# A change to a kernel

A Trainium2 kernel in Tile. Each change is traced through the code before it is run; then its result is given, and at the end why.

## The inputs

From the reference program:

~~~python
D_MODEL = 1024
BATCH = 1
SEQ = 1024
DEPTH = 2
DEC_BATCH = 8
DEC_SEQ = 8
PAST_LEN = 2048
PAGE_SIZE = 128
N_EVEN = (DEPTH + 1) // 2
N_ODD = DEPTH // 2
CHUNK = 128
A_GROUPS = 4
A_GD = 128
A_WIDTH = A_GROUPS * A_GD
POOL_WINDOWS = (2, 4, 8, 16)
B_GD = 128
B_WIDTH = len(POOL_WINDOWS) * B_GD
POOL_CTX = max(POOL_WINDOWS) - 1
AB_IN = 2 * A_WIDTH + B_WIDTH
AB_OUT = A_WIDTH + B_WIDTH
N_HEADS = 16
N_KV = 4
HEAD_DIM = 64
GQA = N_HEADS // N_KV
WINDOW = 128
ROT_DIM = HEAD_DIM // 4
ROPE_THETA = 500000.0
QKV_OUT = (N_HEADS + 2 * N_KV) * HEAD_DIM
N_MEM = 256
MEM_HEADS = 4
MEM_HD = 128
MEM_WIDTH = MEM_HEADS * MEM_HD
D_FF = 2816
CONV_W = 3
EPS = 1e-6
kernel_name = "hybrid_gmlp_pool_swa_mem_convffn_step"
~~~

The reference program's inputs, by name, type and shape:

~~~text
x_prompt: float32 [1, 1024, 1024]
x_sample: float32 [8, 8, 1024]
cache_pool: float32 [1, 8, 15, 512]
cache_swa_k: float32 [1, 8, 128, 4, 64]
cache_swa_v: float32 [1, 8, 128, 4, 64]
cache_mem_k: float32 [2, 8, 256, 4, 128]
cache_mem_v: float32 [2, 8, 256, 4, 128]
cache_ffn_conv: float32 [2, 8, 2, 2816]
mem_prompt: float32 [1, 256, 1024]
ln_mix: float32 [2, 1024]
ln_mem: float32 [2, 1024]
ln_memkv: float32 [2, 1024]
ln_ffn: float32 [2, 1024]
ab_w_in: float32 [1, 1024, 1536]
ab_v_gain: float32 [1, 512]
ab_w_s: float32 [1, 4, 128, 128]
ab_b_s: float32 [1, 4, 128]
ab_pool_w: float32 [1, 4, 128, 128]
ab_pool_scale: float32 [1, 512]
ab_w_out: float32 [1, 1024, 1024]
c_w_qkv: float32 [1, 1024, 1536]
c_q_gain: float32 [1, 64]
c_k_gain: float32 [1, 64]
c_sinks: float32 [1, 16]
c_w_o: float32 [1, 1024, 1024]
m_w_q: float32 [2, 1024, 512]
m_w_kv: float32 [2, 1024, 1024]
m_q_gain: float32 [2, 128]
m_k_gain: float32 [2, 128]
m_w_o: float32 [2, 512, 1024]
f_w_up: float32 [2, 1024, 5632]
f_conv_w: float32 [2, 3, 2816]
f_conv_b: float32 [2, 2816]
f_w_down: float32 [2, 2816, 1024]
~~~

## The kernel

This version passes the check below. Parts that the changes do not touch are left out, as marked.

~~~python
from contextlib import ExitStack
import numpy as np
import concourse.bass as bass
import concourse.tile as tile
from concourse import mybir
from concourse._compat import with_exitstack
F32 = mybir.dt.float32
F32R = mybir.dt.float32r
AF = mybir.ActivationFunctionType
ALU = mybir.AluOpType
AX = mybir.AxisListType
PSUM = bass.MemoryType.PSUM
EPS = 1e-6
D = 1024
KB = 8
DFF = 2816
HB = 22
CHS = [(0, 384), (384, 384), (768, 320)]
NT = 9
NEG = -1.0e30
C_ID = 0
# ... lines 22 to 31 stand in the diff
    p = np.arange(128)
    c[:, C_ID:C_ID + 128] = np.eye(128)
    s = np.arange(256)[None, :]
# ... lines 35 to 42 left out
    for t in range(NT):
        pos = (t * 128 + p if t < 8 else 2048 + p % 8).astype(np.float32)
        ang = pos[:, None] * inv[None, :].astype(np.float32)
        co, si = np.cos(ang), np.sin(ang)
# ... lines 47 to 61 left out
):
    nc = tc.nc
    V, S, P, T = nc.vector, nc.scalar, nc.gpsimd, nc.tensor
    mm = T.matmul
    def pool(name, bufs=1, **kw):
        return tc.tile_pool(name=name, bufs=bufs, reuse_waits="tile", **kw)
    cp = ctx.enter_context(pool("const"))
# ... lines 69 to 74 left out
    def f(ap):
        return ap.bitcast(F32)
    def psA():
        return pa.tile([128, 512], F32, tag="a", name="psa")
    def psB():
        return pb.tile([128, 512], F32, tag="b", name="psb")
    def stage():
        return wp.tile([128, 1024], F32, tag="st", name="st", bufs=3)
    def wtile():
        return wp.tile([128, 2, 1024], F32R, tag="w", name="w", bufs=5)
    def tmp():
# ... lines 86 to 93 stand in the diff
    epst = cp.tile([128, 1], F32, name="epst")
    V.memset(epst, EPS)
    mhalf = cp.tile([128, 8], F32, name="mhalf")
    V.memset(mhalf, -0.5)
    def tr(out, in_, rows=128):
        T.transpose(out, in_, ident[:rows, :rows])
    xh = [xp.tile([128, KB, n], F32R, name=f"xh{c}") for c, (_, n) in enumerate(CHS)]
    xl = [xp.tile([128, KB, n], F32R, name=f"xl{c}") for c, (_, n) in enumerate(CHS)]
    st = stage()
# ... lines 103 to 109 left out
    for src, n in vec_rows:
# ... lines 111 to 117 left out
    ps = psB()
# ... lines 119 to 124 left out
    g_mem = [vec[:, 16 + 8 * l:24 + 8 * l] for l in range(2)]
    g_memkv = [vec[:, 32 + 8 * l:40 + 8 * l] for l in range(2)]
    g_ffn = [vec[:, 48 + 8 * l:56 + 8 * l] for l in range(2)]
# ... lines 128 to 140 stand in the diff
        m = 1024 // k
        nc.sync.dma_start(out=st.rearrange("p (k m) -> p k m", k=k),
                          in_=src[:, c0:c0 + m].rearrange("(k p) m -> p k m", p=128))
        w = split_w(st, (k, m), gain)
        return w.rearrange("p s (k m) -> p s k m", k=k)
    def load_rows(src, r, c0, gain=None):
# ... lines 147 to 167 stand in the diff
        mm(out, lhsT=al, rhs=bh, start=False, stop=last)
    def proj_fm(w, c):
        n = CHS[c][1]
        ps = psA()
        for k in range(KB):
            mm3(ps[:, :n], w[:, 0, k, :], w[:, 1, k, :], xh[c][:, k, :], xl[c][:, k, :], k == 0, k == KB - 1)
# ... lines 174 to 186 stand in the diff
        acc[c] = tp.tile([128, CHS[c][1]], F32, tag=f"acc{c}", name=f"acc{c}")
# ... lines 188 to 194 stand in the diff
        else:
            sq = tmp()
            S.activation(sq[:, :n], src, AF.Square)
            E = P if m % 2 else V
            E.tensor_tensor(out=acc[c], in0=acc[c], in1=sq[:, :n], op=ALU.add)
# ... lines 200 to 202 left out
        V.tensor_tensor(out=t1, in0=ps[:, :n], in1=f(xh[c][:, m, :]), op=ALU.add)
        P.tensor_tensor(out=t1, in0=t1, in1=f(xl[c][:, m, :]), op=ALU.add)
# ... lines 205 to 209 left out
        P.tensor_tensor(out=out, in0=ms[:in_.shape[0], :w], in1=mhalf[:in_.shape[0], :w], op=ALU.pow)
    def norm_fm(c, pl):
        n = CHS[c][1]
        ps = psB()
# ... lines 214 to 221 left out
        ps = psB()
# ... lines 223 to 226 left out
    def split_act(pl, src_n, src, tag="s3"):
        t = pl.tile([128, 2, 384], F32R, tag=tag, name=tag)
        S.activation(t[:, 0, :src_n], src, AF.Copy)
        V.tensor_tensor(out=t[:, 1, :src_n], in0=src, in1=f(t[:, 0, :src_n]), op=ALU.subtract)
        return t
    def load_x(t, ip, ring):
        c, o, w = tile_of(t)
        st = ring[:, 1024 * (t % 4):1024 * (t % 4) + 1024]
# ... lines 235 to 255 left out
    def mix0():
        w_in = ab_w_in[0]
        with ExitStack() as es:
# ... lines 259 to 276 left out
            def prep():
# ... lines 278 to 284 left out
                ps = psB()
                for g in range(4):
                    tr(ps[:, 128 * g:128 * g + 120], st[:120, 128 * g:128 * g + 128], 120)
                V.tensor_copy(cpt[:, :, 0:120], ps.rearrange("p (g r) -> p g r", g=4)[:, :, 0:120])
            def prep_gate():
# ... lines 290 to 296 stand in the diff
                V.tensor_copy(wst.rearrange("p g i -> p (g i)"), ps)
                V.memset(bd, 0.0)
                for n in range(8):
                    nc.sync.dma_start(out=bd[8 * n:8 * n + 8, :, 8 * n:8 * n + 8], in_=wst[0:8, :, 0:8])
                nc.sync.dma_start(out=bsb, in_=ab_b_s[0].partition_broadcast(128))
                nc.sync.dma_start(out=vgb, in_=ab_v_gain[0].partition_broadcast(128))
            def windows(g):
# ... lines 304 to 306 left out
                for i in range(g + 1):
                    k = 1 << i
                    lo = 2 * k - 1
                    nx = wk.tile([128, 1224], F32, tag="ws", name="ws", bufs=2)
                    E = V if i % 2 else P
# ... lines 312 to 314 left out
                po = wk.tile([128, 1224], F32, tag="ws", name="ws", bufs=2)
# ... lines 316 to 424 left out
            src = lambda k, c: (u32 if k < 4 else b32)[:, k % 4, CHS[c][0]:CHS[c][0] + CHS[c][1]]
# ... lines 426 to 430 left out
    def out_proj(src, loader, sp, order):
        ws = {}
        for g, c in order:
# ... lines 434 to 437 left out
            for k in range(KB):
                s3 = split_act(sp, n, src(k, c))
                for i in range(2):
                    w = ws[g][i]
                    mm3(pss[i][:, :n], w[:, 0, k, :], w[:, 1, k, :], s3[:, 0, :n], s3[:, 1, :n], k == 0, k == KB - 1)
                if k == KB - 1:
# ... lines 444 to 464 stand in the diff
        src = cache_ffn_conv[l].rearrange("n r d -> (n r) d")
        ps = psB()
        for q in range(3):
            st = stage()
            nw = 1024 if q < 2 else 768
            nc.sync.dma_start(out=st[:16, :nw], in_=src[:, 1024 * q:1024 * q + nw])
            for k in range(nw // 128):
                hb = 8 * q + k
# ... lines 473 to 475 left out
    def mem(l):
        sc = 128.0 ** -0.5
        with ExitStack() as es:
            bp = es.enter_context(pool(f"mem{l}"))
            t2 = es.enter_context(pool(f"mem{l}t2", 4))
# ... lines 481 to 484 left out
            with ExitStack() as e2:
# ... lines 486 to 509 left out
                for kv in range(2):
                    ws = [load_rows(m_w_kv[l], r, 512 * kv) for r in range(4)]
                    for i in range(2):
                        ps = psA()
                        for k in range(KB):
                            wt = ws[k // 2]
# ... lines 516 to 523 stand in the diff
                        else:
                            S.activation(vm[:, i, :], ps, AF.Copy, scale=rm[i])
                            nc.sync.dma_start(out=o_mem_v[l, 0, 128 * i:128 * i + 128].rearrange("m h d -> m (h d)"), in_=vm[:, i, :])
                for i, kn in enumerate(kns):
                    pt = psB().rearrange("p (h m) -> p h m", h=4)
# ... lines 529 to 531 left out
            s3p = es.enter_context(pool(f"mem{l}s3", 8))
            k4 = es.enter_context(pool(f"mem{l}k4", 4))
            qtp = es.enter_context(pool(f"mem{l}qt", 2))
            otf = bp.tile([128, 4, 1088], F32, name="otf")
            def k4t():
                return k4.tile([128, 1024], F32, tag="k4", name="k4")
            wq = [load_rows(m_w_q[l], r, 0, g_mem[l][:, 2 * r:2 * r + 2]) for r in range(4)]
            qn = {}
            qts = {}
            pts = {}
# ... lines 542 to 550 stand in the diff
                pt = psB().rearrange("p (h m) -> p h m", h=4)
                for h in range(4):
                    tr(pt[:, h, :w], q[:w, 128 * h:128 * h + 128], w)
                qt = qtp.tile([128, 4, 128], F32, tag="qt", name="qt")
                S.activation(qt[:, :, :w], pt[:, :, :w], AF.Copy, scale=mqg[l])
                qts[t] = qt
            def softmax(pss, nh, p4):
                mx = small()
# ... lines 559 to 562 left out
                nm = small()
                V.tensor_scalar(nm[:, :nh], mx[:, :nh], -sc, None, op0=ALU.mult)
                su = small()
# ... lines 566 to 584 left out
            def trp(t):
                c, o, w = tile_of(t)
                if o == 0:
                    pts[c] = [s3p.tile([128, 2, 384], F32, tag="s3", name="s3") for _ in range(4)]
                p4 = p4s.pop(t)
                for hh in range(2):
                    ps = psB().rearrange("p (h k m) -> p h k m", h=2, k=2)
                    for j in range(2):
                        for kb in range(2):
                            tr(ps[:, j, kb, :], p4[:, 2 * hh + j, 128 * kb:128 * kb + 128])
                    S.activation(pts[c][2 * hh][:, :, o:o + 128], ps[:, 0], AF.Copy)
                    V.tensor_copy(pts[c][2 * hh + 1][:, :, o:o + 128], ps[:, 1])
            def pv(c):
                o, n = CHS[c]
                n = min(n, 1024 - o)
                for h in range(4):
                    ps = psB()
                    for kb in range(2):
                        mm(ps[:, :n], lhsT=vm[:, kb, 128 * h:128 * h + 128], rhs=pts[c][h][:, kb, :n], start=(kb == 0), stop=(kb == 1))
                    S.activation(otf[:, h, o:o + n], ps[:, :n], AF.Copy)
# ... lines 605 to 611 left out
            def sample_parts(half):
# ... lines 613 to 615 left out
                def keys(j):
                    n = 4 * half + j
                    kn = stage()
# ... lines 619 to 621 left out
                    for kb in range(2):
                        pt = psB().rearrange("p (h m) -> p h m", h=4)
# ... lines 624 to 629 left out
                def score(j):
                    for h in range(4):
                        mm(ps[32 * j:32 * j + 32, 0:256], lhsT=qmv[:, j, h, :], rhs=ktn[j][:, h, :], start=(h == 0), stop=(h == 3))
                keys(0)
                yield
                for j in range(1, 4):
                    keys(j)
# ... lines 637 to 644 stand in the diff
                for kb in range(2):
                    tr(pt[:, 128 * kb:128 * kb + 128], p1[:, 0, 128 * kb:128 * kb + 128])
# ... lines 647 to 659 stand in the diff
                                in1=cst[:, C_HMASK:C_HMASK + 4].unsqueeze(2).to_broadcast([128, 4, 128]), op=ALU.mult)
                o1 = t2.tile([128, 512], F32, tag="t2", name="t2")
                V.tensor_reduce(out=o1[:, 0:128], in_=om.rearrange("p (h d) -> p d h", h=4), axis=AX.X, op=ALU.add)
                yield
                yield
                pt = psB()
                tr(pt[:, 0:128], o1[:, 0:128])
                o_ = 1024 + 32 * half
                V.tensor_copy(otf[:, :, o_:o_ + 32].rearrange("p h (n t) -> p h n t", t=8),
# ... lines 669 to 676 stand in the diff
                if i > 1:
                    trp(i - 2)
# ... lines 679 to 708 stand in the diff
                    for k in range(4):
                        mm3(ps[:, :n], w[:, 0, k, mo:mo + 128], w[:, 1, k, mo:mo + 128], sp[k][:, 0, :n], sp[k][:, 1, :n], k == 0, k == 3)
                    x_update(c, m, ps)
                    if c == 0 and m == 1:
                        trp(7)
                    elif c == 0 and m == 2:
# ... lines 715 to 722 stand in the diff
            hp = es.enter_context(pool(f"f{l}h", 9))
            gpp = es.enter_context(pool(f"f{l}g", 3))
            x32 = [bp.tile([128, KB, n], F32, name=f"x32_{c}") for c, (_, n) in enumerate(CHS)]
            gtail = bp.tile([128, HB, 18], F32, name="gtail")
# ... lines 727 to 729 left out
            hs = {}
            def gu(hb):
# ... lines 732 to 734 left out
                for c, (o, n) in enumerate(CHS):
# ... lines 736 to 766 left out
                                     cv[:, 258:338].rearrange("p (n r) -> p n r", r=10)[:, :, 0:8], AF.Gelu)
                    P.tensor_tensor(out=ge[:, :n], in0=ge[:, :n], in1=rv[c], op=ALU.mult)
# ... lines 769 to 795 stand in the diff
                    yt = stage()
                    for q in range(2):
                        ps = psB()
                        for k in range(4):
                            tr(ps[:w, 128 * k:128 * k + 128], x32[c][:, 4 * q + k, o:o + w])
                        if q:
                            S.activation(yt[:w, 512:1024], ps[:w], AF.Copy)
                        else:
                            V.tensor_copy(yt[:w, 0:512], ps[:w])
                    if t < 8:
                        nc.sync.dma_start(out=y_prompt[0, 128 * t:128 * t + 128, :], in_=yt)
                    else:
                        nc.sync.dma_start(out=y_sample.rearrange("n t d -> (n t) d"), in_=yt[:64])
            for i in range(HB // 2):
                gu(2 * i)
# ... lines 811 to 817 stand in the diff
                ot = stage()
                nw = 1024 if q < 2 else 768
                for qq in range(0, nw, 512):
                    w_ = min(512, nw - qq)
                    ps = psB()
# ... lines 823 to 829 left out
    def swa():
        sc = 64.0 ** -0.5
        with ExitStack() as es:
            bp = es.enter_context(pool("swa"))
            qo = bp.tile([128, 8, 1088], F32, name="qo")
            if True:
                t2 = es.enter_context(pool("swat2"))
# ... lines 837 to 839 left out
                def k4t():
                    return k4.tile([128, 1088], F32, tag="k4", name="k4")
                kt = kp.tile([128, 2, 1024], F32, name="kts")
# ... lines 843 to 851 stand in the diff
                V.tensor_scalar(nsnk, snk, -1.0, None, op0=ALU.mult)
                snks = bp.tile([128, 2], F32, name="snks")
                for n2 in range(2):
                    for g in range(2):
                        for j in range(4):
                            b = (n2 * 2 + g) * 32 + j * 8
                            for two in range(2):
                                h = (2 * g + two) * 4 + j
                                nc.sync.dma_start(out=snks[b:b + 8, two:two + 1], in_=c_sinks[0, h:h + 1].partition_broadcast(8))
                nsnks = bp.tile([128, 2], F32, name="nsnks")
                V.tensor_scalar(nsnks, snks, -1.0, None, op0=ALU.mult)
# ... lines 863 to 871 stand in the diff
                    rbv = rb[:w, :nh * 16].rearrange("p (h d) -> p h d", h=nh)
                    V.tensor_tensor(out=rav, in0=gv[:, :, 0:16], in1=co.unsqueeze(1).to_broadcast([w, nh, 16]), op=ALU.mult)
                    V.tensor_tensor(out=rbv[:, :, 0:8], in0=gv[:, :, 8:16], in1=si[:, 0:8].unsqueeze(1).to_broadcast([w, nh, 8]), op=ALU.mult)
                    V.tensor_tensor(out=rbv[:, :, 8:16], in0=gv[:, :, 0:8], in1=si[:, 8:16].unsqueeze(1).to_broadcast([w, nh, 8]), op=ALU.mult)
                    V.tensor_tensor(out=gv[:, :, 0:16], in0=rav, in1=rbv, op=ALU.add)
                wkv = [load_rows(c_w_qkv[0], r, 1024, g_mix[1][:, 2 * r:2 * r + 2]) for r in range(4)]
# ... lines 878 to 884 stand in the diff
                        if t == 7:
                            nc.sync.dma_start(out=o_swa_vp[0, 0].rearrange("m h d -> m (h d)"), in_=vv[:, 7, :])
                    else:
# ... lines 888 to 902 stand in the diff
                    q = kns.pop(t)
                    pt = psB().rearrange("p (g m) -> p g m", g=4)
# ... lines 905 to 919 stand in the diff
                    gq = kns.pop(t)
# ... lines 921 to 927 stand in the diff
                    nk = 128 * (t + 1) - k0
                    band = cst[:, C_BAND + 256 - nk:C_BAND + 256]
                    mx = small()
                    pss = []
                    for jp in range(2):
                        pr = [psB().rearrange("p (j m) -> p j m", j=2) for _ in range(2)]
                        for jj in range(2):
                            for two in range(2):
                                mm(pr[two][:, jj, :nk], lhsT=qo[64 * two:64 * two + 64, 4 * g + 2 * jp + jj, 128 * t:128 * t + 128],
# ... lines 937 to 988 stand in the diff
                    for hf in range(2):
                        st = stage()
                        nc.sync.dma_start(out=st.rearrange("p (n c) -> p n c", n=4),
                                          in_=cache_swa_k[0, 4 * hf:4 * hf + 4].rearrange("n m h d -> m n (h d)"))
                        kt4 = k4t().rearrange("p (n g m) -> p n g m", n=4, g=2)
                        for np_ in range(2):
                            pt = psB().rearrange("p (n g m) -> p n g m", n=2, g=2)
# ... lines 996 to 999 left out
                            for nn in range(2):
                                if nn:
                                    S.activation(kt4[:, 2 * np_ + nn, :, 0:128], pt[:, nn], AF.Copy)
                                else:
                                    V.tensor_copy(kt4[:, 2 * np_ + nn, :, 0:128], pt[:, nn])
                        for nn in range(4):
                            n = 4 * hf + nn
# ... lines 1007 to 1013 stand in the diff
                        pc = psB().rearrange("p (n m) -> p n m", n=4)
                        pn = psB()[:, 0:32].rearrange("p (n m) -> p n m", n=4)
                        hs = slice(64 * two, 64 * two + 64)
# ... lines 1017 to 1029 left out
                    mx = small()
# ... lines 1031 to 1059 left out
                    po = psB()
                    pov = po.rearrange("p (n w d) -> p n w d", n=4, w=2)
                    for hf in range(2):
# ... lines 1063 to 1067 left out
                        for nn in range(4):
                            n = 4 * hf + nn
                            n4, n2 = n // 2, n % 2
                            for two in range(2):
                                for g in range(2):
                                    rr = slice(32 * (2 * n2 + g), 32 * (2 * n2 + g) + 32)
# ... lines 1074 to 1080 stand in the diff
                    for n4 in range(4):
                        tr(pt[:, 128 * n4:128 * n4 + 128], ob[:, 128 * n4:128 * n4 + 128])
                    V.tensor_copy(qo[:, :, 1024:1088].rearrange("p h (n t) -> p n h t", t=8),
                                  pt.rearrange("p (n h t) -> p n h t", n=8, t=8))
                def load_wo(m):
                    st = stage()
                    sv = st.rearrange("p (g j m) -> p g j m", g=2, j=4)
                    src = c_w_o[0][:, 128 * m:128 * m + 128].rearrange("(g w j d) m -> w g d j m", g=2, w=2, j=4)
                    for w in range(2):
                        for g in range(2):
                            nc.sync.dma_start(out=sv[64 * w:64 * w + 64, g], in_=src[w, g])
                    wt = split_w(st, None, None)
# ... lines 1093 to 1119 stand in the diff
                order = [(0, 0), (0, 1), (1, 0), (1, 1), (0, 2), (1, 2), (2, 0), (2, 1), (2, 2), (3, 0), (3, 1), (3, 2)]
                for i, (g, c, k) in enumerate(out_proj(src, load_wo, sp, order)):
                    if i % 4 == 2:
                        next(smp, None)
# ... lines 1124 to 1141 left out
def kernel(**inputs):
# ... lines 1143 to 1146 left out
    for name in _INS + ["consts"]:
        a = np.ascontiguousarray(inputs[name]) if name != "consts" else _shape_consts()
        arrays[f"in_{name}_dram"] = a
        args.append(nc.dram_tensor(f"in_{name}_dram", a.shape, mybir.dt.from_np(a.dtype), kind="ExternalInput").ap())
    for i, shape in enumerate(_OUTS):
        args.append(nc.dram_tensor(f"out_{i}_dram", shape, F32, kind="ExternalOutput").ap())
# ... lines 1153 to 1156 left out
~~~

## The check

Each version is built for the chip and then run in the instruction-level simulator with its race detector on. The run must end, and the outputs must be finite and agree with the reference within bounds. A version can fail by a data race, a semaphore race, a deadlock, NaN or inf, wrong values, a read of memory that it has not written, or a refusal by the build. The simulator fills memory that was never written with NaN and refuses most reads of bytes that still belong to an earlier tile. Tile gives a tile its slot at its first write; tiles of one tag take their slots in the order in which the code first writes them, while other ready work may be reordered; a deadlock over slots is found when the kernel is built.

## Change 1, to the kernel above

~~~diff
--- before.py
+++ after.py
@@ -22,10 +22,11 @@
 C_BAND = 128
 C_SMASK = 384
 C_HMASK = 520
-C_TRIL = 524
-C_COS = 652
-C_SIN = 796
-C_CNT = 940
+C_CNT = 524
+C_SB = 588
+C_TRIL = 588
+C_COS = 716
+C_SIN = 860
 C_END = 1004
 def _shape_consts():
     c = np.zeros((128, C_END), np.float32)
@@ -86,8 +87,8 @@
         return tp.tile([128, 384], F32, tag="t", name="t", bufs=5)
     def small(tag="s", w=8, bufs=12):
         return sm.tile([128, w], F32, tag=tag, name=tag, bufs=bufs)
-    cst = cp.tile([128, C_END], F32, name="cst")
-    nc.sync.dma_start(out=cst, in_=consts)
+    cst = cp.tile([128, C_SB], F32, name="cst")
+    nc.sync.dma_start(out=cst, in_=consts[:, 0:C_SB])
     ident = cst[:, C_ID:C_ID + 128]
     ones = cp.tile([128, 128], F32, name="ones")
     V.memset(ones, 1.0)
@@ -128,13 +129,13 @@
     p_scale = vec[:, 64:68]
     mqg = [vec[:, 68 + l:69 + l] for l in range(2)]
     conv_v = [vec[:, 70 + 88 * l:158 + 88 * l] for l in range(2)]
-    def split_w(st, shape, gain):
+    def split_w(st, shape, gain, eng=None):
         if gain is not None:
             v = st.rearrange("p (k m) -> p k m", k=shape[0])
             P.tensor_tensor(out=v, in0=v, in1=gain.unsqueeze(2).to_broadcast([128, shape[0], shape[1]]), op=ALU.mult)
         w = wtile()
         S.activation(w[:, 0, :], st, AF.Copy)
-        P.tensor_tensor(out=w[:, 1, :], in0=st, in1=f(w[:, 0, :]), op=ALU.subtract)
+        (eng or P).tensor_tensor(out=w[:, 1, :], in0=st, in1=f(w[:, 0, :]), op=ALU.subtract)
         return w
     def load_cols(src, c0, gain=None, k=KB):
         st = stage()
@@ -147,21 +148,8 @@
         st = stage()
         nc.sync.dma_start(out=st.rearrange("p (k m) -> p k m", k=2),
                           in_=src[r * 256:r * 256 + 256, c0:c0 + 512].rearrange("(k p) m -> p k m", p=128))
-        w = wtile()
-        wv = w.rearrange("p s (k m) -> p s k m", k=2)
-        if gain is None:
-            S.activation(w[:, 0, :], st, AF.Copy)
-            V.tensor_tensor(out=w[:, 1, :], in0=st, in1=f(w[:, 0, :]), op=ALU.subtract)
-        else:
-            for k in range(2):
-                sk = st[:, 512 * k:512 * k + 512]
-                S.activation(wv[:, 0, k, :], sk, AF.Copy, scale=gain[:, k:k + 1])
-                V.scalar_tensor_tensor(out=wv[:, 1, k, :], in0=sk, scalar=gain[:, k:k + 1], in1=f(wv[:, 0, k, :]), op0=ALU.mult, op1=ALU.subtract)
-        return wv
-    def load_full(src, r):
-        st = stage()
-        nc.sync.dma_start(out=st, in_=src[r * 128:r * 128 + 128, :])
-        return split_w(st, None, None)
+        w = split_w(st, (2, 512), gain, V if r % 2 else P)
+        return w.rearrange("p s (k m) -> p s k m", k=2)
     def mm3(out, ah, al, bh, bl, first, last):
         mm(out, lhsT=ah, rhs=bh, start=first, stop=False)
         mm(out, lhsT=ah, rhs=bl, start=False, stop=False)
@@ -174,13 +162,15 @@
         return ps
     def tile_of(t):
         return t // 3, (t % 3) * 128, (128 if t < 8 else 64)
-    def proj_tm(ws, t):
+    def proj_tm(ws, t, mid=None):
         c, o, w = tile_of(t)
         ps = psA()
         for k in range(KB):
             wt = ws[k // 2]
             mm3(ps[:w, :], xh[c][:, k, o:o + w], xl[c][:, k, o:o + w], wt[:, 0, k % 2, :], wt[:, 1, k % 2, :],
                 k == 0, k == KB - 1)
+            if k == 3 and mid:
+                mid()
         return ps
     acc = [None] * 3
     def new_acc(c):
@@ -188,7 +178,7 @@
     def split_x(c, m, src):
         n = CHS[c][1]
         S.activation(xh[c][:, m, :], src, AF.Copy)
-        V.tensor_tensor(out=xl[c][:, m, :], in0=src, in1=f(xh[c][:, m, :]), op=ALU.subtract)
+        (V if m % 2 else P).tensor_tensor(out=xl[c][:, m, :], in0=src, in1=f(xh[c][:, m, :]), op=ALU.subtract)
         if m == 0:
             new_acc(c)
             S.activation(acc[c], src, AF.Square)
@@ -290,7 +280,8 @@
                 st = stage()
                 wsn = st[:, :512].rearrange("p (g j) -> p g j", g=4)
                 nc.sync.dma_start(out=wsn, in_=ab_w_s[0].rearrange("g i j -> i g j"))
-                V.tensor_tensor(out=wsn, in0=wsn, in1=cst[:, C_TRIL:C_TRIL + 128].unsqueeze(1).to_broadcast([128, 4, 128]), op=ALU.mult)
+                nc.sync.dma_start(out=st[:, 512:640], in_=consts[:, C_TRIL:C_TRIL + 128])
+                V.tensor_tensor(out=wsn, in0=wsn, in1=st[:, 512:640].unsqueeze(1).to_broadcast([128, 4, 128]), op=ALU.mult)
                 ps = psB()
                 for g in range(4):
                     tr(ps[:, 128 * g:128 * g + 128], st[:, 128 * g:128 * g + 128])
@@ -444,21 +435,21 @@
                     for i in range(2):
                         x_update(c, 2 * g + i, pss[i])
                 yield g, c, k
-    def head_norm(pl, ps, w, nh, hd, r, tags=("t2", "t2")):
-        n = nh * hd
-        def nb(tag):
-            return {"t2": 4, "q": 1, "gq": 2}[tag]
-        q = pl.tile([128, 512], F32, tag=tags[0], name=tags[0], bufs=nb(tags[0]))
-        S.activation(q[:w, :n], ps, AF.Copy, scale=r[:w])
-        sq = pl.tile([128, 512], F32, tag=tags[1], name=tags[1], bufs=nb(tags[1]))
-        P.tensor_tensor(out=sq[:w, :n], in0=q[:w, :n], in1=q[:w, :n], op=ALU.mult)
+    def head_norm(q, ps, nh, hd, r, view):
+        w, n = ps.shape[0], nh * hd
+        S.activation(q, ps, AF.Square, scale=r)
         ss = small()
-        V.tensor_reduce(out=ss[:w, :nh], in_=sq[:w, :n].rearrange("p (h d) -> p h d", h=nh), axis=AX.X, op=ALU.add)
+        V.tensor_reduce(out=ss[:w, :nh], in_=q.rearrange("p (h d) -> p h d", h=nh), axis=AX.X, op=ALU.add)
         rs = small()
         rsq(rs[:w, :nh], ss[:w, :nh], 1.0 / hd)
-        qv = q[:w, :n].rearrange("p (h d) -> p h d", h=nh)
-        V.tensor_tensor(out=qv, in0=qv, in1=rs[:w, :nh].unsqueeze(2).to_broadcast([w, nh, hd]), op=ALU.mult)
-        return q, sq
+        V.tensor_scalar(rs[:w, :nh], rs[:w, :nh], r, None, op0=ALU.mult)
+        if len(view.shape) == 3:
+            V.tensor_tensor(out=view, in0=ps.rearrange("p (h d) -> p h d", h=nh),
+                            in1=rs[:w, :nh].unsqueeze(2).to_broadcast([w, nh, hd]), op=ALU.mult)
+        else:
+            a, b = view.shape[1:3]
+            V.tensor_tensor(out=view, in0=ps.rearrange("p (a b d) -> p a b d", a=a, b=b),
+                            in1=rs[:w, :nh].rearrange("p (a b) -> p a b", a=a).unsqueeze(3).to_broadcast([w, a, b, hd]), op=ALU.mult)
     cctxs = {}
     def conv_ctx(l):
         cctx = cp.tile([128, HB, 16], F32, tag="cctx", name="cctx")
@@ -516,8 +507,9 @@
                             mm3(ps, mt[:, 0, k, 128 * i:128 * i + 128], mt[:, 1, k, 128 * i:128 * i + 128],
                                 wt[:, 0, k % 2, :], wt[:, 1, k % 2, :], k == 0, k == KB - 1)
                         if kv == 0:
-                            kn, _ = head_norm(t2, ps, 128, 4, 128, rm[i])
+                            kn = t2.tile([128, 512], F32, tag="t2", name="t2")
                             kv3 = kn.rearrange("p (h d) -> p h d", h=4)
+                            head_norm(kn, ps, 4, 128, rm[i], kv3)
                             P.tensor_tensor(out=kv3, in0=kv3, in1=kgb.unsqueeze(1).to_broadcast([128, 4, 128]), op=ALU.mult)
                             nc.sync.dma_start(out=o_mem_k[l, 0, 128 * i:128 * i + 128].rearrange("m h d -> m (h d)"), in_=kn)
                             kns.append(kn)
@@ -542,9 +534,11 @@
             p4s = {}
             def qproj(t):
                 c, o, w = tile_of(t)
-                ps = proj_tm(wq, t)
+                ps = proj_tm(wq, t, (lambda: trq(t - 1)) if t else None)
                 r = norm_tm(t)
-                qn[t], _ = head_norm(t2, ps[:w], w, 4, 128, r)
+                q = t2.tile([128, 512], F32, tag="t2", name="t2")
+                head_norm(q[:w], ps[:w], 4, 128, r[:w], q[:w].rearrange("p (h d) -> p h d", h=4))
+                qn[t] = q
             def trq(t):
                 c, o, w = tile_of(t)
                 q = qn.pop(t)
@@ -637,8 +631,14 @@
                     score(j - 1)
                     yield
                 score(3)
+                vns = []
+                for j in range(4):
+                    vn = k4t().rearrange("p (k c) -> p k c", k=2)
+                    nc.sync.dma_start(out=vn, in_=cache_mem_v[l, 4 * half + j].rearrange("(k p) h d -> p k (h d)", p=128))
+                    vns.append(vn)
                 p1 = t2.tile([128, 512], F32, tag="t2", name="t2")[:, 0:256].unsqueeze(1)
                 softmax([ps[:, 0:256].unsqueeze(1)], 1, p1)
+                yield
                 yield
                 yield
                 pt = psB()
@@ -647,13 +647,11 @@
                 pts_ = t2.tile([128, 512], F32, tag="t2", name="t2")
                 V.tensor_copy(pts_[:, 0:256], pt[:, 0:256])
                 yield
+                yield
                 po = psB()
                 for j in range(4):
-                    n = 4 * half + j
-                    vn = k4t().rearrange("p (k c) -> p k c", k=2)
-                    nc.sync.dma_start(out=vn, in_=cache_mem_v[l, n].rearrange("(k p) h d -> p k (h d)", p=128))
                     for kb in range(2):
-                        mm(po[32 * j:32 * j + 32, :], lhsT=pts_[:, 128 * kb + 32 * j:128 * kb + 32 * j + 32], rhs=vn[:, kb, :],
+                        mm(po[32 * j:32 * j + 32, :], lhsT=pts_[:, 128 * kb + 32 * j:128 * kb + 32 * j + 32], rhs=vns[j][:, kb, :],
                            start=(kb == 0), stop=(kb == 1))
                 om = t2.tile([128, 512], F32, tag="t2", name="t2")
                 V.tensor_tensor(out=om.rearrange("p (h d) -> p h d", h=4), in0=po.rearrange("p (h d) -> p h d", h=4),
@@ -669,8 +667,6 @@
                               pt[:, 0:128].rearrange("p (n h t) -> p h n t", n=4, h=4))
                 yield
             for i in range(NT):
-                if i:
-                    trq(i - 1)
                 qproj(i)
                 if i:
                     scores(i - 1)
@@ -679,30 +675,20 @@
                 if i in (5, 8):
                     pv(i // 3 - 1)
             def all_samples():
-                a, b = sample_parts(0), sample_parts(1)
-                for _ in range(5):
-                    next(a)
-                    yield
-                for _ in range(5):
-                    next(b)
-                    yield
-                    next(a, None)
-                    yield
-                for _ in a:
-                    yield
-                for _ in b:
-                    yield
+                for half in range(2):
+                    yield from sample_parts(half)
             parts = all_samples()
             wo = [load_cols(m_w_o[l], 256 * i, k=4) for i in range(4)]
             trq(8)
             expand_q()
-            for c in range(3):
+            for j, (hf, c) in enumerate([(0, 0), (1, 0), (0, 1), (1, 1), (0, 2), (1, 2)]):
                 o, n = CHS[c]
-                if c == 2:
+                if j == 4:
                     for _ in parts:
                         pass
-                sp = [split_act(s3p, n, otf[:, k, o:o + n]) for k in range(4)]
-                for m in range(8):
+                if hf == 0:
+                    sp = [split_act(s3p, n, otf[:, k, o:o + n]) for k in range(4)]
+                for m in range(4 * hf, 4 * hf + 4):
                     ps = psA()
                     w = wo[m // 2]
                     mo = 128 * (m % 2)
@@ -715,8 +701,7 @@
                         pv(2)
                     else:
                         next(parts, None)
-                        if (c, m) > (0, 4):
-                            next(parts, None)
+                        next(parts, None)
     def ffn(l, last):
         with ExitStack() as es:
             bp = es.enter_context(pool(f"f{l}"))
@@ -769,27 +754,31 @@
                     pu = proj_fm(wu, c)
                     V.tensor_tensor(out=ge[:, :n], in0=ge[:, :n], in1=pu[:, :n], op=ALU.mult)
                     hs[hb, c] = split_act(hp, n, ge[:, :n], "h")
+            def load_down(i):
+                return [load_rows(f_w_down[l], i, 512 * hf) for hf in range(2)]
             def down(i, wd=None):
                 hbs = (2 * i, 2 * i + 1)
-                wd = wd or [load_full(f_w_down[l], hb) for hb in hbs]
+                wd = wd or load_down(i)
                 fin = i == HB // 2 - 1
-                for c, (o, n) in enumerate(CHS):
-                    for m in range(KB):
-                        ps = psB()
-                        for j, hb in enumerate(hbs):
-                            h = hs[hb, c]
-                            mm3(ps[:, :n], wd[j][:, 0, 128 * m:128 * m + 128], wd[j][:, 1, 128 * m:128 * m + 128],
-                                h[:, 0, :n], h[:, 1, :n], j == 0, j == 1)
-                        xm = x32[c][:, m, :]
-                        if i == 0:
-                            V.tensor_tensor(out=xm, in0=ps[:, :n], in1=f(xh[c][:, m, :]), op=ALU.add)
-                            P.tensor_tensor(out=xm, in0=xm, in1=f(xl[c][:, m, :]), op=ALU.add)
-                        else:
-                            V.tensor_tensor(out=xm, in0=ps[:, :n], in1=xm, op=ALU.add)
-                        if fin and not last:
-                            split_x(c, m, xm)
-                    if fin and last:
-                        final(c)
+                for hf in range(2):
+                    for c, (o, n) in enumerate(CHS):
+                        for m in range(4 * hf, 4 * hf + 4):
+                            ps = psB()
+                            mo = 128 * (m % 4)
+                            for j, hb in enumerate(hbs):
+                                h = hs[hb, c]
+                                mm3(ps[:, :n], wd[hf][:, 0, j, mo:mo + 128], wd[hf][:, 1, j, mo:mo + 128],
+                                    h[:, 0, :n], h[:, 1, :n], j == 0, j == 1)
+                            xm = x32[c][:, m, :]
+                            if i == 0:
+                                V.tensor_tensor(out=xm, in0=ps[:, :n], in1=f(xh[c][:, m, :]), op=ALU.add)
+                                P.tensor_tensor(out=xm, in0=xm, in1=f(xl[c][:, m, :]), op=ALU.add)
+                            else:
+                                V.tensor_tensor(out=xm, in0=ps[:, :n], in1=xm, op=ALU.add)
+                            if fin and not last:
+                                split_x(c, m, xm)
+                        if fin and last and hf:
+                            final(c)
             def final(c):
                 for t in range(3 * c, 3 * c + 3):
                     _, o, w = tile_of(t)
@@ -811,7 +800,7 @@
                 if i:
                     down(i - 1)
                 gu(2 * i + 1)
-            wd = [load_full(f_w_down[l], hb) for hb in (HB - 2, HB - 1)]
+            wd = load_down(HB // 2 - 1)
             if not last:
                 down(HB // 2 - 1, wd)
             for q in range(3):
@@ -843,9 +832,28 @@
                 vv = kp.tile([128, 8, 256], F32, name="vv")
                 ktn = bp.tile([128, 2, 64], F32, name="ktn")
                 vs = bp.tile([64, 256], F32, name="vs")
-                gains = bp.tile([128, 2, 64], F32, name="swg")
-                nc.sync.dma_start(out=gains[:, 0, :], in_=c_q_gain[0].partition_broadcast(128))
-                nc.sync.dma_start(out=gains[:, 1, :], in_=c_k_gain[0].partition_broadcast(128))
+                kgr = bp.tile([128, 64], F32, name="kgr")
+                tabs = bp.tile([128, 2, 2, NT * 16], F32, name="tabs")
+                st = stage()
+                grow = st[0:2, 0:128]
+                nc.sync.dma_start(out=st[:, 128:416], in_=consts[:, C_COS:C_COS + 288])
+                gcol = bp.tile([128, 2], F32, name="gcol")
+                for i, gsrc in enumerate((c_q_gain, c_k_gain)):
+                    for two in range(2):
+                        nc.sync.dma_start(out=st[i:i + 1, 64 * two:64 * two + 64], in_=gsrc)
+                    nc.sync.dma_start(out=kgr, in_=gsrc[0].partition_broadcast(128))
+                    cot = st[:, 128:272].rearrange("p (t d) -> p t d", d=16)
+                    sit = st[:, 272:416].rearrange("p (t d) -> p t d", d=16)
+                    tv = tabs[:, i].rearrange("p s (t d) -> p s t d", d=16)
+                    V.tensor_tensor(out=tv[:, 0], in0=cot, in1=kgr[:, 0:16].unsqueeze(1).to_broadcast([128, NT, 16]), op=ALU.mult)
+                    V.tensor_tensor(out=tv[:, 1, :, 0:8], in0=sit[:, :, 0:8], in1=kgr[:, 8:16].unsqueeze(1).to_broadcast([128, NT, 8]), op=ALU.mult)
+                    V.tensor_tensor(out=tv[:, 1, :, 8:16], in0=sit[:, :, 8:16], in1=kgr[:, 0:8].unsqueeze(1).to_broadcast([128, NT, 8]), op=ALU.mult)
+                V.memset(kgr[:, 0:16], 1.0)
+                for two in range(2):
+                    V.memset(st[0:2, 64 * two:64 * two + 16], 1.0)
+                ps = psB()
+                tr(ps[:, 0:2], grow[0:2, :], 2)
+                V.tensor_copy(gcol, ps[:, 0:2])
                 snk = bp.tile([128, 16], F32, name="snk")
                 nc.sync.dma_start(out=snk, in_=c_sinks[0].partition_broadcast(128))
                 nsnk = bp.tile([128, 16], F32, name="nsnk")
@@ -863,9 +871,9 @@
                 nc.sync.dma_start(out=o_swa_ks[0, :, 0:120], in_=cache_swa_k[0, :, 8:128])
                 nc.sync.dma_start(out=o_swa_vs[0, :, 0:120], in_=cache_swa_v[0, :, 8:128])
                 rt = {}
-                def rope(gv, t, w, nh):
-                    co = cst[:w, C_COS + 16 * t:C_COS + 16 * t + 16]
-                    si = cst[:w, C_SIN + 16 * t:C_SIN + 16 * t + 16]
+                def rope(gv, t, w, nh, qk):
+                    co = tabs[:w, qk, 0, 16 * t:16 * t + 16]
+                    si = tabs[:w, qk, 1, 16 * t:16 * t + 16]
                     ra = t2.tile([128, 128], F32, tag="ra", name="ra", bufs=1)
                     rb = t2.tile([128, 128], F32, tag="rb", name="rb", bufs=1)
                     rav = ra[:w, :nh * 16].rearrange("p (h d) -> p h d", h=nh)
@@ -878,7 +886,7 @@
                 kns = {}
                 def kv_tile(t):
                     c, o, w = tile_of(t)
-                    ps = proj_tm(wkv, t)
+                    ps = proj_tm(wkv, t, (lambda: trk(t - 1)) if t else None)
                     rt[t] = norm_tm(t, f"r{t}")
                     if t < 8:
                         S.activation(vv[:, t, :], ps[:, 256:512], AF.Copy, scale=rt[t])
@@ -888,15 +896,19 @@
                         S.activation(vs, ps[:64, 256:512], AF.Copy, scale=rt[t][:64])
                         for n in range(8):
                             nc.sync.dma_start(out=o_swa_vs[0, n, 120:128].rearrange("m h d -> m (h d)"), in_=vs[8 * n:8 * n + 8, :])
-                    q, _ = head_norm(t2, ps[:w, 0:256], w, 4, 64, rt[t], ("gq", "q"))
+                    q = t2.tile([128, 512], F32, tag="gq", name="gq", bufs=2)
                     gv = q[:w, 0:256].rearrange("p (h d) -> p h d", h=4)
-                    P.tensor_tensor(out=gv, in0=gv, in1=gains[:w, 1, :].unsqueeze(1).to_broadcast([w, 4, 64]), op=ALU.mult)
-                    rope(gv, t, w, 4)
+                    head_norm(q[:w, 0:256], ps[:w, 0:256], 4, 64, rt[t][:w], gv)
+                    rope(gv, t, w, 4, 1)
+                    if t >= 7:
+                        qg = t2.tile([128, 512], F32, tag="pT", name="pT", bufs=4)
+                        P.tensor_tensor(out=qg[:w, 0:256].rearrange("p (h d) -> p h d", h=4), in0=gv,
+                                        in1=kgr[:w].unsqueeze(1).to_broadcast([w, 4, 64]), op=ALU.mult)
                     if t == 7:
-                        nc.sync.dma_start(out=o_swa_kp[0, 0].rearrange("m h d -> m (h d)"), in_=q[:, 0:256])
+                        nc.sync.dma_start(out=o_swa_kp[0, 0].rearrange("m h d -> m (h d)"), in_=qg[:, 0:256])
                     if t == 8:
                         for n in range(8):
-                            nc.sync.dma_start(out=o_swa_ks[0, n, 120:128].rearrange("m h d -> m (h d)"), in_=q[8 * n:8 * n + 8, 0:256])
+                            nc.sync.dma_start(out=o_swa_ks[0, n, 120:128].rearrange("m h d -> m (h d)"), in_=qg[8 * n:8 * n + 8, 0:256])
                     kns[t] = q
                 def trk(t):
                     c, o, w = tile_of(t)
@@ -905,15 +917,13 @@
                     for g in range(2):
                         tr(pt[:, g, :w], q[:w, 128 * g:128 * g + 128], w)
                     dst = kt[:, :, 128 * t:128 * t + 128] if t < 8 else ktn
-                    S.activation(dst, pt[:, 0:2, :w], AF.Copy)
-                def q_tile(wq, t, g):
+                    S.activation(dst, pt[:, 0:2, :w], AF.Copy, scale=gcol[:, 1:2])
+                def q_tile(wq, t, g, mid):
                     c, o, w = tile_of(t)
-                    ps = proj_tm(wq, t)
-                    q, gq = head_norm(t2, ps[:w], w, 8, 64, rt[t], ("q", "gq"))
-                    gv = gq[:w].rearrange("p (j two d) -> p two j d", two=2, d=64)
-                    P.tensor_tensor(out=gv, in0=q[:w].rearrange("p (two j d) -> p two j d", two=2, d=64),
-                                    in1=gains[:w, 0, :].unsqueeze(1).unsqueeze(1).to_broadcast([w, 2, 4, 64]), op=ALU.mult)
-                    rope(gq[:w].rearrange("p (h d) -> p h d", d=64), t, w, 8)
+                    ps = proj_tm(wq, t, mid)
+                    gq = t2.tile([128, 512], F32, tag="gq", name="gq", bufs=2)
+                    head_norm(gq[:w], ps[:w], 8, 64, rt[t][:w], gq[:w].rearrange("p (j two d) -> p two j d", two=2, d=64))
+                    rope(gq[:w].rearrange("p (h d) -> p h d", d=64), t, w, 8, 0)
                     kns[t] = gq
                 def trq(t, g):
                     c, o, w = tile_of(t)
@@ -921,7 +931,7 @@
                     pt = psB().rearrange("p (j m) -> p j m", j=4)
                     for j in range(4):
                         tr(pt[:, j, :w], gq[:w, 128 * j:128 * j + 128], w)
-                    S.activation(qo[:, 4 * g:4 * g + 4, 128 * t:128 * t + w], pt[:, :, :w], AF.Copy)
+                    S.activation(qo[:, 4 * g:4 * g + 4, 128 * t:128 * t + w], pt[:, :, :w], AF.Copy, scale=gcol[:, 0:1])
                 p4q = {}
                 def scores(t, g):
                     k0 = 128 * max(t - 1, 0)
@@ -937,52 +947,46 @@
                                    rhs=kt[64 * two:64 * two + 64, g, k0:k0 + nk], start=True, stop=True)
                         pss.append(pr)
                     p4s = [k4t()[:, 0:1024].rearrange("p (j m) -> p j m", j=4)[:, :, :nk] for _ in range(2)]
-                    for j in range(4):
-                        for two in range(2):
+                    nm, es_, su, rc = small(), small(), small(), small()
+                    for two in range(2):
+                        hh = slice(4 * two, 4 * two + 4)
+                        hs = slice(8 * g + 4 * two, 8 * g + 4 * two + 4)
+                        for j in range(4):
                             V.tensor_tensor_reduce(out=p4s[two][:, j, :], in0=pss[j // 2][two][:, j % 2, :nk], in1=band, scale=1.0, scalar=NEG,
                                                    op0=ALU.add, op1=ALU.max, accum_out=mx[:, 4 * two + j:4 * two + j + 1])
-                    nm = small()
-                    V.scalar_tensor_tensor(out=nm, in0=mx, scalar=-sc, in1=nsnk[:, 8 * g:8 * g + 8], op0=ALU.mult, op1=ALU.min)
-                    es_ = small()
-                    V.tensor_tensor(out=es_, in0=nm, in1=snk[:, 8 * g:8 * g + 8], op=ALU.add)
-                    S.activation(es_, es_, AF.Exp)
-                    su = small()
-                    for two in range(2):
+                        V.scalar_tensor_tensor(out=nm[:, hh], in0=mx[:, hh], scalar=-sc, in1=nsnk[:, hs], op0=ALU.mult, op1=ALU.min)
+                        V.tensor_tensor(out=es_[:, hh], in0=nm[:, hh], in1=snk[:, hs], op=ALU.add)
                         for j in range(4):
                             h = 4 * two + j
                             S.activation(p4s[two][:, j, :], p4s[two][:, j, :], AF.Exp, bias=nm[:, h:h + 1], scale=sc, accum_out=su[:, h:h + 1])
-                    V.tensor_tensor(out=su, in0=su, in1=es_, op=ALU.add)
-                    rc = small()
-                    V.reciprocal(rc, su)
-                    for two in range(2):
-                        E = V if two else P
-                        E.tensor_tensor(out=p4s[two], in0=p4s[two], in1=rc[:, 4 * two:4 * two + 4].unsqueeze(2).to_broadcast([128, 4, nk]), op=ALU.mult)
+                        S.activation(es_[:, hh], es_[:, hh], AF.Exp)
+                        V.tensor_tensor(out=su[:, hh], in0=su[:, hh], in1=es_[:, hh], op=ALU.add)
+                        V.reciprocal(rc[:, hh], su[:, hh])
+                        E = P if two else V
+                        E.tensor_tensor(out=p4s[two], in0=p4s[two], in1=rc[:, hh].unsqueeze(2).to_broadcast([128, 4, nk]), op=ALU.mult)
                     p4q[t] = p4s
-                def attend(t, g):
+                pTs = {}
+                def trp(t, g):
                     p4s = p4q.pop(t)
                     nb = min(t, 1) + 1
+                    for two in range(2):
+                        for kb in range(nb):
+                            pt = psA()
+                            for j in range(4):
+                                tr(pt[:, 128 * j:128 * j + 128], p4s[two][:, j, 128 * kb:128 * kb + 128])
+                            pT = t2.tile([128, 512], F32, tag="pT", name="pT", bufs=4)
+                            if kb:
+                                S.activation(pT, pt, AF.Copy)
+                            else:
+                                V.tensor_copy(pT, pt)
+                            pTs[two, kb] = pT
+                def pv(t, g):
+                    nb = min(t, 1) + 1
                     po = psA()
-                    pTs = {}
-                    def trp(two, kb):
-                        pt = psA()
-                        for j in range(4):
-                            tr(pt[:, 128 * j:128 * j + 128], p4s[two][:, j, 128 * kb:128 * kb + 128])
-                        pT = t2.tile([128, 512], F32, tag="pT", name="pT", bufs=3)
-                        if two:
-                            S.activation(pT, pt, AF.Copy)
-                        else:
-                            V.tensor_copy(pT, pt)
-                        pTs[two, kb] = pT
-                    def pv(kb):
+                    for kb in range(nb):
                         for two in range(2):
                             mm(po[64 * two:64 * two + 64, :], lhsT=vv[:, t + 1 - nb + kb, 64 * (2 * g + two):64 * (2 * g + two) + 64],
                                rhs=pTs[two, kb], start=(kb == 0), stop=(kb == nb - 1))
-                    for kb in range(nb):
-                        trp(0, kb)
-                        trp(1, kb)
-                        if kb:
-                            pv(kb - 1)
-                    pv(nb - 1)
                     S.activation(qo[:, 4 * g:4 * g + 4, 128 * t:128 * t + 128], po.rearrange("p (j m) -> p j m", j=4), AF.Copy)
                 def samples():
                     kts = []
@@ -1007,7 +1011,7 @@
                             V.tensor_copy(kt4[:, nn, :, 128:136], ktn[:, :, 8 * n:8 * n + 8])
                         kts.append(kt4)
                         yield
-                    qs = t2.tile([128, 512], F32, tag="pT", name="pT", bufs=3).rearrange("p (n h t) -> p n h t", n=8, h=8)
+                    qs = t2.tile([128, 512], F32, tag="pT", name="pT", bufs=4).rearrange("p (n h t) -> p n h t", n=8, h=8)
                     V.tensor_copy(qs, qo[:, :, 1024:1088].rearrange("p h (n t) -> p n h t", t=8))
                     s4 = k4t().rearrange("p (w n m) -> p w n m", w=2, n=4)
                     for two in range(2):
@@ -1074,7 +1078,7 @@
                                     kvh = 64 * (2 * g + two)
                                     mm(pov[rr, n4, two, :], lhsT=pts[:, 4 * two + n4, rr], rhs=vc[:, nn, kvh:kvh + 64], start=True, stop=False)
                                     mm(pov[rr, n4, two, :], lhsT=ptt[:, 4 * two + n4, rr], rhs=vn8[:, nn, kvh:kvh + 64], start=False, stop=True)
-                    ob = t2.tile([128, 512], F32, tag="pT", name="pT", bufs=3)
+                    ob = t2.tile([128, 512], F32, tag="pT", name="pT", bufs=4)
                     S.activation(ob, po, AF.Copy)
                     yield
                     pt = psB()
@@ -1093,27 +1097,31 @@
                     return wt.rearrange("p s (k m) -> p s k m", k=KB)
                 for t in range(NT):
                     kv_tile(t)
-                    if t:
-                        trk(t - 1)
                 seq = [(t, g) for g in range(2) for t in range(NT)]
                 wq = None
                 for i, (t, g) in enumerate(seq):
                     if t == 0:
                         wq = [load_rows(c_w_qkv[0], r, 512 * g, g_mix[1][:, 2 * r:2 * r + 2]) for r in range(4)]
-                    if i == 0:
-                        trk(8)
-                    else:
-                        trq(*seq[i - 1])
-                    q_tile(wq, t, g)
+                    def mid():
+                        if i == 0:
+                            trk(8)
+                        else:
+                            trq(*seq[i - 1])
+                        if i > 2 and seq[i - 3][0] < 8:
+                            pv(*seq[i - 3])
+                    q_tile(wq, t, g, mid)
+                    if i > 1 and seq[i - 2][0] < 8:
+                        trp(*seq[i - 2])
                     if i and seq[i - 1][0] < 8:
                         scores(*seq[i - 1])
-                    if i > 1 and seq[i - 2][0] < 8:
-                        attend(*seq[i - 2])
                 trq(8, 1)
+                pv(6, 1)
                 smp = samples()
                 for _ in range(2):
                     next(smp)
-                attend(7, 1)
+                trp(7, 1)
+                next(smp)
+                pv(7, 1)
                 e2.close()
                 sp = es.enter_context(pool("swao", 5))
                 src = lambda k, c: qo[:, k, CHS[c][0]:CHS[c][0] + CHS[c][1]]
~~~

### Trace

1. The hunks, in order.
- Constants: `C_CNT` 524, `C_TRIL` 588, `C_COS` 716, `C_SIN` 860; `cst` shrinks to 588 columns.
- `split_w` takes an engine; `load_rows` goes through it; `load_full` is gone.
- `proj_tm` takes `mid`, called after k = 3.
- `split_x` subtracts on P for even m.
- `prep_gate` loads the mask into `st[:, 512:640]`.
- `head_norm` squares into the destination and multiplies from PSUM.
- `mem`: one t2 tile per q, `trq` moves into `mid`, `vns` are loaded early, the halves run in sequence.
- `ffn`: `down` splits by column half.
- `swa`: `tabs`, `kgr`, `gcol`; `scores` per `two`; `attend` becomes `trp` and `pv`; `pT` has 4 slots; one more `next(smp)`.

2. Do the constants still line up? CNT 524..588, TRIL 588..716, COS 716..860 (9*16 = 144), SIN 860..1004. `consts[:, C_COS:C_COS + 288]` covers COS and SIN exactly. Visible users of TRIL, COS and SIN now read DRAM copies; `cst` retains ID, BAND, SMASK, HMASK and CNT. The mask DMA fills columns 512..639, and `wsn` holds 0..511, so the multiply reads written bytes.

3. `load_rows`: `st` is [128, 1024], viewed as (2, 512), with gain [128, 2]. P scales in place, S writes `w[:, 0, :]`, then V or P subtracts. Row block k of `st` pairs with gain column k, as before. All operands are in SBUF.

4. `split_x` on P: can `src` be PSUM? The Trainium skill's PSUM page states that GpSimd cannot touch PSUM. Visible callers pass `xm`, a slice of `x32`; `x_update` builds `t1` in place with P, so that is SBUF too. `load_x`'s body is left out; whether it calls `split_x` on a bank is not shown.

5. `head_norm`: Square with scale r gives (ps*r)^2; the reduce gives ss; `rsq` gives rs; `rs` is multiplied by r; the view becomes ps*r*rs. The old value was (ps*r)*rs. Each `tensor_tensor` has one PSUM input. For q, a = 2, b = 4, input head 4*two + j lands at column (2j + two)*64, the old layout. The Square scratch covers the same bytes, and the reduce reads it before the overwrite; Tile tracks that hazard.

6. `mid` opens another PSUM tile inside an accumulation. Does a start flag clear the outer group's bits? The clear covers one bank, and each `psA`/`psB` tile of 512 fp32 fills its own bank. In `mem`, `qproj(1)` runs `trq(0)` at k = 3, then `scores(0)` reads `qts[0]`; at i = 8 `trq(7)` runs, and `trq(8)` stands after the loop. No tile is read before its writer.

7. `mem` samples: `vns` are four k4 tiles in a pool of 4, and the keys were consumed by `score(0..3)`, all earlier in code. `p4` of t = 7 is released by `trp(7)` at m = 1; before it only the first pair of `next` runs, so at most a few k4 tiles are live. The pair list (0,0),(1,0),(0,1)... is (hf, c): c = 0 m 0..3, c = 0 m 4..7, then c = 1. The order is unchanged. At j = 4 the samples are exhausted before `split_act` reads `otf` for c = 2, and `pv(2)` ran at c = 0. The halves no longer overlap, so fewer t2 tiles live at once.

8. `ffn`: `load_rows(f_w_down[l], i, 512*hf)` takes rows 256i..256i+255, index j being hidden block 2i + j, columns 512hf. Use `wd[hf][:, 0, j, mo:...]` with mo = 128*(m % 4) matches. h tiles live through both halves, still 6 + 3 of 9 slots. `acc` has one tag per c, so three open accumulators fit. `final(c)` runs at hf = 1, after all 8 m.

9. `swa` tables: i = 0 loads q gains into `kgr` and builds `tabs[:, 0]`; i = 1 overwrites with k gains. Sine entry 0..7 takes gain 8..15, which multiplies `gv[8:16]`; entry 8..15 takes gain 0..7. That equals gain then rotation. `gcol` comes from rows 0 and 1 of `st`, with positions 0..15 and 64..79 set to 1, so rotated dims are not scaled twice. Partition 64*two + d matches both `kt` and `qo`. `qg` applies `kgr` with its first 16 set to 1, so the stored keys agree. The cached keys come from DRAM and bypass the scale; `ktn` receives it.

10. `scores`: hs = 8g + 4two .. +4 matches head 8g + 4two + j. Columns hh of `mx`, `nm`, `su`, `rc` are written before they are read, within each `two`.

11. `trp`/`pv` schedule. i = 3: mid does `trq` of seq 2, `pv` of seq 0, then `trp` of seq 1. i = 10: `pv` of seq 7. i = 17: `pv` of (5,1), `trp(6,1)`, `scores(7,1)`. Afterwards `pv(6,1)`, `trp(7,1)`, `pv(7,1)`. The dictionary is read before being overwritten, and 4 pT tiles fit 4 slots.

12. Does the third `next(smp)` deadlock? `trp(7,1)` holds all 4 `pT` slots; `qs` is a fifth, first written before `pv(7,1)` in code. Its slot needs the `pv(7,1)` matmuls. Those read `pTs` and `vv` and write a `psA` tile; nothing in them reads `qs`. Tile may schedule that ready work while `qs` waits, and the visible sample scores (`pc`, `pn`) use `psB`, so they do not precede `po` under tag "a". The closing copy to `qo` is not needed for the release. The left-out sample lines could hold a `psA` tile ahead of the next yield; none is printed. On the printed lines no cycle forms.

13. Space: `cst` saves 1664 B; `tabs` adds 2304 B, `kgr` replaces 512 B with 256 B, `pT` gains 2048 B while tag q loses 2048 B. Net growth is small.

14. Weighing: no certain fault was found. The riskiest new access is `qs` taking a `pT` slot ahead of `pv(7,1)`; it closes because `po = psA()` and its matmuls depend only on `pTs` and `vv`. The P subtract in `split_x` remains open only through unseen callers. The forecast is a pass.

Verdict before the run: it passes the check (chance of passing: 73 in 100).

### Result

The version deadlocked.

~~~text
DeadlockException: Deadlock detected!
Tile pT_14585 (needed by I-14586, InstTensorCopy from kernel.py::1015) is waiting for a slot of tag 'pT' (without tag= or offset=, a tile's tag is its name) of pool 'swat2' (bufs=4); all of that tag's slots are held by pT_14562, pT_14569, pT_14576, pT_14583.
Tile st_15658 (needed by I-15659, InstDMACopy from kernel.py::1095) is waiting for a slot of tag 'st' (without tag= or offset=, a tile's tag is its name) of pool 'w' (bufs=3); all of that tag's slots are held by st_14889, st_14928, st_15380.
Tile w_15385 (needed by I-15386, InstActivation from kernel.py::137) is waiting for a slot of tag 'w' (without tag= or offset=, a tile's tag is its name) of pool 'w' (bufs=5); all of that tag's slots are held by w_14675, w_14683, w_14996, w_15004, w_15377.
If the tiles on a line above must be live at the same time, raise bufs= for their tag or give some of them another tag.
  line 1161, in kernel: with tile.TileContext(nc, schedule_with_timeline_sim=True) as tc:
~~~

## Trying a fix

The message's first line says the copy at line 1015, the one into `qs`, waits for a fifth `pT` slot in `swat2`. All four slots hold the tiles of `trp(7, 1)`: two values of `two`, `nb` = 2. Only the matmuls of `pv(7, 1)` release them, and the change puts its third `next(smp)`, which writes `qs`, before them. Tiles of tag "a" are first written in code order, so a `psA` tile in the left-out sample lines that depends on `qs` would hold back `po`; that link is a guess, not printed. The `st` and `w` lines are later loads. A repair can give `qs` a slot independent of `pv(7, 1)`. Tag `gq` has the same shape, and `trq(7, 1)` and `trq(8, 1)` come earlier and free it. This keeps the new order and needs no space.

~~~diff
--- before.py
+++ after.py
@@ -1012,5 +1012,5 @@
                         kts.append(kt4)
                         yield
-                    qs = t2.tile([128, 512], F32, tag="pT", name="pT", bufs=4).rearrange("p (n h t) -> p n h t", n=8, h=8)
+                    qs = t2.tile([128, 512], F32, tag="gq", name="gq", bufs=2).rearrange("p (n h t) -> p n h t", n=8, h=8)
                     V.tensor_copy(qs, qo[:, :, 1024:1088].rearrange("p h (n t) -> p n h t", t=8))
                     s4 = k4t().rearrange("p (w n m) -> p w n m", w=2, n=4)
~~~

The last two `gq` tiles are read by transposes that precede the samples, so `qs` gets a slot without `pv(7, 1)`, and the four `pT` tiles can then be released. No space is added. The remaining risk is `ob`, the other `pT` tile of the samples: if no left-out yield stands before it, it also comes ahead of `pv(7, 1)`. A pool or bank count in the left-out lines could hide a second cycle. A pass is more likely. Chance of passing: 80 in 100.

The patched version passed the check.

The pass confirms that the `pT` slot taken by `qs` closed the cycle: with `qs` under `gq`, the third `next(smp)` stays before `pv(7, 1)` and the build orders everything. The fault is cured for the check, though the patched version was not run on a chip. Nothing of the change is given up. The `psA` link was a guess at left-out lines, and the run does not show it, so what kept `pv(7, 1)` from running while the copy waited is not shown. The slot is not the only place to mend: the call order, with the third `next(smp)` after `pv(7, 1)`, would also put the readers ahead of `qs`, though that was not tried.

## Why change 1 failed

A slot is reused only after the last access of the tile that holds it, a rule that comes from Tile; so a deadlock arises when a first write waits for such a slot, no other slot of the tag can come free, and the readers of the tiles that hold them in turn wait for that write or for something that depends on it. In the starting kernel `attend(7, 1)` held the transposes and the matmuls together and followed only two `next(smp)` calls, so `qs` was written after the readers.

On a chip. The build stops while the instructions are being ordered, so no program exists and nothing reaches a chip.

The trace in hindsight. Step 12 went wrong. It found the exact place, "`trp(7,1)` holds all 4 `pT` slots; `qs` is a fifth", and then closed it with "Tile may schedule that ready work while `qs` waits". The step took it as a guarantee that `pv(7, 1)` would overtake the blocked copy and everything that depends on it. It named the possible `psA` tile in the left-out sample lines and then set it aside because none is printed.

The printed code gave the warning by count: a fifth first write under `bufs=4`, placed before the readers of the four earlier tiles.

Step 11 ended on "4 pT tiles fit 4 slots" without counting `qs` in the same window; that holds for the loop but not for the tail. Step 14 named `qs` as the riskiest access and then repeated the unproved closure.

To carry over. When a change splits a function into a producer and a consumer and puts a generator step between them, count the tag's tiles over that gap: one more first write than `bufs` before the readers is a deadlock risk, and independence of the readers' operands alone does not close it.
